# A change to a kernel

A Trainium2 kernel in Tile for eight cores. Each change is traced through the code before it is run; then its result is given, and at the end why.

## The inputs

From the reference program:

~~~python
D_MODEL = 1024
BATCH = 1
SEQ = 256
DEPTH = 4
N_MIXERS = 3
Q_BLOCK = 128
RMS_EPS = 1e-6
SB_HEADS = 16
SB_HEAD_DIM = D_MODEL // SB_HEADS
S5_GROUP = 16
S5_GROUPS = D_MODEL // S5_GROUP
S5_STATE = 64
S5_DT_MIN = 1e-3
S5_DT_MAX = 1e-1
MLA_HEADS = 16
MLA_NOPE = 64
MLA_ROPE = 32
MLA_V = 64
MLA_Q_RANK = 384
MLA_KV_RANK = 256
ROPE_THETA = 10000.0
D_FF = 2816
N_EXPERTS = 8
TOP_K = 2
D_FF_EXPERT = 1408
N_SB = (DEPTH + 2) // 3
N_S5 = (DEPTH + 1) // 3
N_MLA = DEPTH // 3
N_DENSE = (DEPTH + 1) // 2
N_MOE = DEPTH // 2
kernel_name = 'hybrid_stickbreak_s5_mla_moe_trunk'
~~~

The reference program's inputs, by name, type and shape, before any split over the cores:

~~~text
x: bfloat16 [1, 256, 1024]
norm_mix: bfloat16 [4, 1024]
norm_ffn: bfloat16 [4, 1024]
final_norm: bfloat16 [1024]
sb_w_qkv: bfloat16 [2, 1024, 3072]
sb_w_o: bfloat16 [2, 1024, 1024]
s5_lambda_re: bfloat16 [1, 64, 64]
s5_lambda_im: bfloat16 [1, 64, 64]
s5_log_dt: bfloat16 [1, 64]
s5_b_re: bfloat16 [1, 64, 64, 16]
s5_b_im: bfloat16 [1, 64, 64, 16]
s5_c_re: bfloat16 [1, 64, 16, 64]
s5_c_im: bfloat16 [1, 64, 16, 64]
s5_d: bfloat16 [1, 1024]
s5_w_glu: bfloat16 [1, 1024, 2048]
mla_w_in: bfloat16 [1, 1024, 672]
mla_q_norm: bfloat16 [1, 384]
mla_w_q_b: bfloat16 [1, 384, 1536]
mla_kv_norm: bfloat16 [1, 256]
mla_w_kv_b: bfloat16 [1, 256, 2048]
mla_w_o: bfloat16 [1, 1024, 1024]
ffn_w_gate_up: bfloat16 [2, 1024, 5632]
ffn_w_down: bfloat16 [2, 2816, 1024]
moe_w_router: bfloat16 [2, 1024, 8]
moe_b_router: bfloat16 [2, 8]
moe_w_gate_up: bfloat16 [2, 8, 1024, 2816]
moe_w_down: bfloat16 [2, 8, 1408, 1024]
~~~

## The kernel

This version passes the check below. Parts that the changes do not touch are left out, as marked.

~~~python
import math
import numpy as np
import ml_dtypes
import concourse.bass as bass
import concourse.tile as tile
from concourse import mybir
BF = mybir.dt.bfloat16
F32 = mybir.dt.float32
F16 = mybir.dt.float16
I32 = mybir.dt.int32
AF = mybir.ActivationFunctionType
OP = mybir.AluOpType
GROUPS = [list(range(8))]
# ... lines 14 to 16 left out
LNEXP, SILU, GELU = "natural_log_exp_and_others", "silu_and_others", "gelu_apprx_tanh_and_others"
# ... lines 18 to 46 left out
    cols["iota"] = np.tile(np.arange(1, 257, dtype=np.float32), (128, 1))
# ... lines 48 to 57 left out
    tau = np.concatenate([np.arange(9), [1], np.arange(7, -1, -1)]).astype(np.float32)
    off = np.concatenate([np.repeat(0.25, 9), [0.0], np.repeat(-0.25, 8)]).astype(np.float32)
    cols["tau"] = np.tile(tau, (128, 1))
# ... lines 61 to 63 left out
    ang = np.arange(256, dtype=np.float32)[:, None] * inv[None, :]
# ... lines 65 to 72 left out
class _Behind:
    def __init__(self, k, eng, after):
        self.k, self.eng, self.after = k, eng, after
    def __getattr__(self, name):
        f = getattr(self.eng, name)
        def g(*a, **kw):
            i = f(*a, **kw)
            self.k.dep(i, self.after, False)
            return i
        return g
class _K:
    def __init__(self, tc, ins, outs, stop=99):
        self.tc, self.nc, self.ins, self.outs, self.stop = tc, tc.nc, ins, outs, stop
        self.after = None
    def t(self, pool, shape, dt, name, tag=None, **kw):
        if name == "ffa":
            kw["bufs"] = 3
        if name in ("na", "L", "W", "ffs", "ffa32", "mqT", "mkT", "mlarr", "mlamx", "mlaP", "mlasm", "mlaPb", "mlaPT"):
            kw["bufs"] = 2
        return pool.tile(shape, dt, name=name, tag=tag or name, **kw)
    def ps(self, name):
        return self.psp.tile([128, 512], F32, name=name, tag="mm")
    def dep(self, inst, after, sync=True):
        cls = mybir.DependencyClass.Sync if sync else mybir.DependencyClass.NoSync
        self.tc.add_manual_dep(
            inst.ins, after.ins.name, mybir.DependencyInfo(cls, mybir.DependencyReason.DATA), reason="pace"
        )
    def rsqrt(self, out, in_, scale):
        self.nc.scalar.activation(out, in_, AF.Ln, scale=scale, bias=self.epst[0 : in_.shape[0], :])
        self.nc.scalar.activation(out, out, AF.Exp, scale=-0.5)
    def pre(self, name):
        return self.tc.keep_in_program_order(self.nc.scalar.preload_act_table_set(name))
    def load(self, out, in_):
        i = self.nc.sync.dma_start(out=out, in_=in_)
        if self.after is not None:
            self.dep(i, self.after)
        return i
    def exchange(self, dst, src, **kw):
        with self.tc.collective(replica_groups=GROUPS, shared_outs=[dst], sems=1) as cc:
            (recv,) = cc.sems
            inc = cc.remote_dma_broadcast_einops(dst, src, remote_sem=recv, **kw)
            self.xw = cc.wait_inc(recv, inc, acquire=[dst])
    def consts(self):
# ... lines 116 to 124 stand in the diff
            c[k] = T[:, o : o + v.shape[1]]
            o += v.shape[1]
        c["ident"] = c["ij"][:, 0:128]
        zz = self.t(cp, [128, 512], BF, "zero512")
        nc.vector.memset(zz[:], 0.0)
        c["zero512"], c["zeros"] = zz[:], zz[:, 0:128]
        on = self.t(cp, [128, 256], BF, "onesc")
        nc.gpsimd.memset(on[:, 0:128], 1.0)
        nc.gpsimd.memset(on[:, 128:256], -1.0)
        c["ones"], c["negones"] = on[:, 0:128], on[:, 128:256]
        of = self.t(cp, [1, 32], F32, "onesf")
        nc.gpsimd.memset(of[:], 1.0)
# ... lines 137 to 145 stand in the diff
        c["selw"] = sw[:]
        ff, rope, own = _const_f()
        arr = np.concatenate(list(ff.values()), 1).astype(np.float32)
        tf = nc.inline_tensor(arr, name="ctab_f")
        TF = self.t(cp, [128, arr.shape[1]], F32, "ctabf")
        self.load(TF[:], tf[:, :])
        o = 0
        for k, v in ff.items():
            c[k] = TF[:, o : o + v.shape[1]]
            o += v.shape[1]
    def consts3(self):
        nc, cp, c = self.nc, self.cp, self.c
        ff, rope, own = _const_f()
        rt = nc.inline_tensor(rope, name="ctab_rope")
        R = self.t(cp, [128, 512], F32, "rope")
# ... lines 161 to 163 left out
        self.ropeown = self.t(cp, [128, 64], F32, "ropeown")
        self.load(self.ropeown[64:96, :], ownt[bass.ds(self.pid, 1), :, :].rearrange("a p f -> (a p) f"))
        oht = nc.inline_tensor(np.eye(8, dtype=np.float32), name="ctab_oh")
        self.oneh = self.t(cp, [128, 8], F32, "oneh")
        self.load(self.oneh[:], oht[bass.ds(self.pid, 1), :].rearrange("a e -> (a e)").partition_broadcast(128))
    def warm(self, n, rhs):
        for _ in range(n):
            self.nc.tensor.matmul(
                self.wps[:, 0 : rhs.free_size()], lhsT=self.c["zeros"][0 : rhs.shape[0], :], rhs=rhs, start=True, stop=True
            )
    def pump(self, after, *closures):
        self.after = after
        for f in closures:
            f()
# ... lines 178 to 195 stand in the diff
        mm = nc.tensor.matmul(ps[:, 0:77], lhsT=self.gnat[:], rhs=self.c["ident"][0:77, 0:77], start=True, stop=True)
        self.dep(mm, self.pin, False)
        nc.vector.tensor_copy(self.g[:, 32:77], ps[:, 32:77])
    def gain(self, kind, l):
        o = {"mix": 8 * l, "ffn": 32 + 8 * l, "fin": 64}[kind]
        return self.g[:, o : o + 8]
    def start(self):
        nc, cp, ins, sp = self.nc, self.cp, self.ins, self.sp
# ... lines 204 to 228 stand in the diff
            ps = self.ps("htp")
            for j in range(2):
# ... lines 231 to 237 stand in the diff
            if k % 2:
# ... lines 239 to 246 stand in the diff
        ps = self.ps("xops")
        for k in range(8):
            mm = nc.tensor.matmul(
                ps[:, k * 32 : k * 32 + 32], lhsT=self.xo[:, k * 128 : k * 128 + 128], rhs=ident[0:32, 0:32], start=True, stop=True
# ... lines 251 to 253 left out
    def norm(self, g, f32=False, nxt=None):
        nc, sp = self.nc, self.sp
        x = self.x
        sq = self.t(sp, [128, 8, 32], BF, "sq")
        nc.vector.tensor_tensor(sq[:], x[:], x[:], op=OP.mult)
        xg = self.t(sp, [128, 8, 32], F32, "xg")
        nc.gpsimd.tensor_tensor(xg[:], x[:], g.unsqueeze(2).to_broadcast([128, 8, 32]), op=OP.mult)
        ps = self.ps("ssq")
        for k in range(8):
            nc.tensor.matmul(ps[:, 0:32], lhsT=self.c["ones"], rhs=sq[:, k, :], start=(k == 0), stop=(k == 7))
        self.warm(4, sq[:].rearrange("p k n -> p (k n)"))
        rs = self.t(sp, [128, 32], F32, "rs")
# ... lines 266 to 269 left out
        rb = rs[:].unsqueeze(1).to_broadcast([128, 8, 32])
        self.hop = nc.vector.tensor_tensor(h[:], xg[:], rb, op=OP.mult)
        if not f32:
            return h
# ... lines 274 to 279 stand in the diff
        self.exchange(
            hall[:].rearrange("p r k n -> p r (k n)"), h[:].rearrange("p k n -> p (k n)"), repeat="R p f -> S p R f"
        )
        return hall
    def reduce_add(self, pss, hook=None, warm=6):
        nc = self.nc
        part = self.t(self.hp, [128, 8, 8, 32], F16, "part")
        for j, ps in enumerate(pss):
            dst = part[:, :, 2 * j : 2 * j + 2, :].rearrange("p s k n -> p k s n")
            src = ps[:].rearrange("p (k s n) -> p k s n", k=2, s=8)
            if j % 2:
                nc.scalar.copy(dst, src)
            else:
                nc.vector.tensor_copy(dst, src)
# ... lines 294 to 307 stand in the diff
        nc = self.nc
        pss = []
        for j in range(4):
            ps = self.ps("opj")
            for q in range(2):
                m = 2 * j + q
                for i in range(nk):
                    mm = nc.tensor.matmul(
# ... lines 316 to 320 left out
                    )
# ... lines 322 to 328 stand in the diff
            self.pin = nc.tensor.matmul(
# ... lines 330 to 336 stand in the diff
                pt[:, b * 128 : b * 128 + 128], lhsT=vT[:, b * 128 : b * 128 + 128], rhs=self.c["ident"], start=True, stop=True
            )
# ... lines 339 to 345 stand in the diff
        kT = self.t(sp, [128, 256], F16, "kT")
        ps = self.ps("sbqk")
        for i in range(2):
            for k in range(8):
                m = nc.tensor.matmul(
                    ps[:, i * 256 : i * 256 + 256], lhsT=wq[:, k, i * 128 : i * 128 + 128], rhs=ht(k), start=(k == 0), stop=(k == 7)
# ... lines 352 to 360 stand in the diff
        L = [self.t(sp, [128, 384], F16, "L") for _ in R2]
        W = [self.t(sp, [128, 384], F16, "W") for _ in R2]
        na = [self.t(sp, [128, 384], F32, "na") for _ in R2]
        for hd in R2:
            nc.tensor.matmul(pz[hd][:, 0:384], lhsT=c["ident"], rhs=c["masksb"], start=True, stop=False)
# ... lines 366 to 383 left out
        po = self.ps("sbo")
        oT = self.t(sp, [128, 256], F16, "oT")
        for hd in R2:
            nc.tensor.matmul(po[hs[hd], 0:256], lhsT=v[:, 0, hs[hd]], rhs=W[hd][:, 0:256], start=True, stop=False)
# ... lines 388 to 395 stand in the diff
            ps = self.ps("ffg")
            for half in range(2):
                for k in range(8):
                    mm = nc.tensor.matmul(
                        ps[0:m, half * 256 : half * 256 + 256],
                        lhsT=gu[:, k, half * 352 + 128 * i : half * 352 + 128 * i + m],
                        rhs=hall[:, :, k, :],
                        start=(k == 0),
                        stop=(k == 7),
# ... lines 405 to 414 stand in the diff
        return self.out_proj([dn[0:m, i, :] for i, m in enumerate((128, 128, 96))], 3, acts)
    def moe(self, l, slot, pump, pump2):
# ... lines 417 to 447 stand in the diff
                nc.tensor.matmul(
                    pq[0:32, k * 128 : k * 128 + 128], lhsT=h[:, 4 * q + k, :], rhs=c["ident"], start=True, stop=True
                )
            if q:
# ... lines 452 to 503 stand in the diff
        for q in range(2):
            ps = self.ps("xs")
# ... lines 506 to 538 left out
            nc.tensor.matmul(pg[:, j * 128 : j * 128 + 128], lhsT=selg[:, j, :], rhs=c["ident"], start=True, stop=True)
        sgt = self.t(sp, [128, 256], F16, "selgt")
        nc.scalar.copy(sgt[:], pg[:, 0:256])
        dn = self.w[f"mdn{slot}"]
        y = self.t(self.hp, [128, 1024], F16, "moey", "recv")
        py = [self.ps("mdn") for _ in range(2)]
# ... lines 545 to 552 left out
        for q in range(4):
# ... lines 554 to 557 left out
            dst = part[:, :, 2 * q : 2 * q + 2, :].rearrange("p s k n -> p k s n")
            src = ps[:].rearrange("p (k s n) -> p k s n", k=2, s=8)
            if ch:
                V.tensor_tensor(dst, dst, src, op=OP.add)
            elif q % 2:
                self.act_last = nc.scalar.copy(dst, src)
            else:
# ... lines 565 to 571 stand in the diff
            ld(lam[:, 0, :], ins["s5_lambda_re"][0])
            ld(lam[:, 1, :], ins["s5_lambda_im"][0])
            ldt = T([128, 8], BF, "s5ldt")
            ld(ldt[:], ins["s5_log_dt"][0, :].partition_broadcast(128))
            b = T([128, 2, 8, 16], BF, "s5b")
            for i, nm in enumerate(("s5_b_re", "s5_b_im")):
                for q in range(2):
                    ld(b[64 * q : 64 * q + 64, i], ins[nm][0].rearrange("g p c -> p g c"))
            cn = T([128, 2, 64], BF, "s5cn")
            ld(cn[:, 0, :], ins["s5_c_re"][0].rearrange("g c p -> (g c) p"))
            ld(cn[:, 1, :], ins["s5_c_im"][0].rearrange("g c p -> (g c) p"))
            dn = T([8, 16], BF, "s5dn")
            ld(dn[:], ins["s5_d"][0, :].rearrange("(g c) -> g c", c=16))
            self.s5l = (T, lam, ldt, b, cn, dn)
# ... lines 586 to 601 stand in the diff
                    ps[:, 8 * i : 8 * i + 8], lhsT=lam2[:, i].rearrange("g a p -> g (a p)"), rhs=i8, start=True, stop=True
                )
                self.dep(mm, self.pin, False)
                nc.tensor.matmul(
                    ps[:, 64 + 128 * i : 192 + 128 * i],
                    lhsT=cn2[:, i].rearrange("g a p -> g (a p)"),
                    rhs=c["ident"],
                    start=True,
                    stop=True,
# ... lines 611 to 655 stand in the diff
            frac(ph[:], pht[:])
            self.s5a = (T, b, cc, ccn, dgd, lre, lim, ang, mag, m8, ph, frac)
    def s5_pre_b(self):
        nc, cp, ins, c = self.nc, self.cp, self.ins, self.c
        T, b, cc, ccn, dgd, lre, lim, ang, mag, m8, ph, frac = self.s5a
# ... lines 661 to 674 left out
        nc, cp, ins, c = self.nc, self.cp, self.ins, self.c
        T, b, cc, ccn, dgd, lre, lim, ang, mag, m8, ph, frac = self.s5a
# ... lines 677 to 780 left out
                    nc.tensor.matmul(ps[:, o : o + 128], lhsT=c["ident"], rhs=dgd[:, g, :], start=False, stop=True)
# ... lines 782 to 786 left out
    def s5(self, l, pump):
        nc, sp, c, V = self.nc, self.sp, self.c, self.nc.vector
# ... lines 789 to 792 left out
        py = self.ps("s5y")
# ... lines 794 to 807 left out
        fl = lambda a: a.rearrange("p g n -> p (g n)")
# ... lines 809 to 865 left out
        V.scalar_tensor_tensor(fl(m[:]), th[:], 1.0, pg[:, 0:256], op0=OP.add, op1=OP.mult)
        md = self.t(sp, [128, 8, 32], F16, "s5md")
        self.exchange(md[:], m[:], rearrange="R p S n -> S p R n")
# ... lines 869 to 875 stand in the diff
            for k in range(8):
# ... lines 877 to 879 left out
        for j in range(2):
            for k in range(8):
                nc.tensor.matmul(
# ... lines 883 to 885 left out
                    start=(k == 0),
# ... lines 887 to 893 stand in the diff
        pn = self.ps("mlan")
        for j in range(5):
            o = 0 if j < 3 else 32
            nc.tensor.matmul(pn[:, o : o + 32], lhsT=c["ones"], rhs=sq[:, j, :], start=(j in (0, 3)), stop=(j in (2, 4)))
        gq = self.g[:, 72:77]
        V.tensor_tensor(cc[:], cc[:], gq.unsqueeze(2).to_broadcast([128, 5, 32]), op=OP.mult)
        rs = self.t(sp, [128, 64], F32, "mlars")
        self.rsqrt(rs[:], pn[:, 0:64], 1.0)
        pay = self.mlapay
        V.tensor_tensor(pay[:, 0:3, :], cc[:, 0:3], rs[:, 0:32].unsqueeze(1).to_broadcast([128, 3, 32]), op=OP.mult)
# ... lines 904 to 910 stand in the diff
        wq, wqs, wkv, wo = self.w["wqb"], self.w["wqsw"], self.w["wkvb"], self.w["mlao"]
        rope = c["rope"].rearrange("p (a n) -> p a n", a=2)
        tr = lambda j: call[:, :, j, :].rearrange("p r n -> p n r")
        scale = 96.0 ** -0.5
        R2 = range(2)
        hs = [slice(64 * hd, 64 * hd + 64) for hd in R2]
        qT = [self.t(sp, [128, 256], F16, "mqT") for _ in R2]
        kT = [self.t(sp, [128, 256], F16, "mkT") for _ in R2]
        pq, pS, P, Pb, PT, sm = [], [], [], [], [], []
# ... lines 920 to 942 left out
            nc.tensor.matmul(p_[:, 0:384], lhsT=c["ident"], rhs=c["maskml"], start=True, stop=False)
# ... lines 944 to 983 left out
    def weights(self):
# ... lines 985 to 1000 stand in the diff
                self.load(
                    a[:, :, i * 352 : i * 352 + 352],
                    ins["ffn_w_gate_up"][s, :, bass.ds(pid * 352 + i * 2816, 352)].rearrange("(k p) c -> p k c", p=128),
                )
            b = T([128, 3, 1024], f"dn{s}", tag="dn")
# ... lines 1006 to 1016 stand in the diff
            nc.gpsimd.tensor_copy(bf[:], b[:])
            w[f"router{s}"], w[f"rbias{s}"] = f, bf
# ... lines 1019 to 1049 left out
        def moeg(s, k0, k1):
            gu = w.setdefault(f"mgu{s}", [])
            for k in range(k0, k1):
                a = self.mp.tile([128, 2816], BF, name=f"mgu{s}_{k}", tag=f"mgu{k}")
                for i in range(2):
                    self.load(
                        a[:, i * 1408 : i * 1408 + 1408],
                        ins["moe_w_gate_up"][s, 0, k * 128 : k * 128 + 128, i * 1408 : i * 1408 + 1408],
                    )
                gu.append(a)
        def moed(s, i0, i1):
# ... lines 1061 to 1063 left out
            for i in range(i0, i1, 2):
                e = min(i + 2, i1)
                self.load(b[:, i:e, :], ins["moe_w_down"][s, 0, i * 128 : e * 128, :].rearrange("(k p) c -> p k c", p=128))
# ... lines 1067 to 1084 stand in the diff
    def build(self):
        tc, nc = self.tc, self.nc
        self.pid = nc.sync.partition_id()
        with (
# ... lines 1089 to 1092 left out
            tc.sbuf_pool(name="hp", bufs=1) as self.hp,
            tc.psum_pool(name="psp", bufs=7) as self.psp,
# ... lines 1095 to 1105 stand in the diff
            nc.gpsimd.memset(self.zs[:], 0.0)
# ... lines 1107 to 1117 stand in the diff
                    self.s5_pre_a()
                    self.dep(self.pre(SILU), self.magop, False)
                    self.s5_pre_b()
                    self.pre(LNEXP)
# ... lines 1122 to 1133 stand in the diff
    def rest(self):
        early = self.wp
        with self.tc.sbuf_pool(name="late", bufs=1) as late:
# ... lines 1137 to 1145 left out
            if self.stop > 4:
# ... lines 1147 to 1153 stand in the diff
            if self.stop > 7:
# ... lines 1155 to 1162 stand in the diff
~~~

## The check

Each version is built for the chip and then run in the instruction-level simulator with its race detector on. The run must end, and the outputs must be finite and agree with the reference within bounds. A version can fail by a data race, a semaphore race, a deadlock, NaN or inf, wrong values, a read of memory that it has not written, or a refusal by the build. The simulator fills memory that was never written with NaN and refuses most reads of bytes that still belong to an earlier tile. Tile gives a tile its slot at its first write; tiles of one tag take their slots in the order in which the code first writes them, while other ready work may be reordered; a deadlock over slots is found when the kernel is built.

## Change 1, to the kernel above

~~~diff
--- before.py
+++ after.py
@@ -116,9 +116,10 @@
         nc, cp = self.nc, self.cp
         bfc = _const_bf()
         arr = np.concatenate(list(bfc.values()), 1).astype(ml_dtypes.bfloat16)
-        tb = nc.inline_tensor(arr, name="ctab_bf")
-        T = self.t(cp, [128, arr.shape[1]], BF, "ctab")
-        nc.scalar.dma_start(out=T[:], in_=tb[:, :])
+        t0 = nc.inline_tensor(np.ascontiguousarray(arr[:, 0:256]), name="ctab_id")
+        self.tb = nc.inline_tensor(np.ascontiguousarray(arr[:, 256:]), name="ctab_bf")
+        T = self.ctab = self.t(cp, [128, arr.shape[1]], BF, "ctab")
+        nc.scalar.dma_start(out=T[:, 0:256], in_=t0[:, :])
         o = 0
         self.c = c = {}
         for k, v in bfc.items():
@@ -137,9 +138,7 @@
         c["onesf"] = of[:]
     def consts2(self):
         nc, cp, c = self.nc, self.cp, self.c
-        idf = self.t(cp, [128, 128], F32, "identf")
-        nc.gpsimd.tensor_copy(idf[:], c["ident"])
-        c["identf"] = idf[:]
+        self.load(self.ctab[:, 256:], self.tb[:, :])
         sw = self.t(cp, [128, 8, 240], BF, "selw")
         nc.gpsimd.memset(sw[:], 0.0)
         nc.gpsimd.tensor_copy(sw[:, :, 112:128], c["ident"].rearrange("p (s c) -> p s c", s=8))
@@ -178,18 +177,18 @@
         self.after = None
     def gains(self):
         nc, cp, ins = self.nc, self.cp, self.ins
-        nat = self.t(cp, [77, 128], BF, "gnat")
-        L = lambda o, i: nc.scalar.dma_start(out=o, in_=i)
-        L(nat[0:32, :], ins["norm_mix"][:, :].rearrange("l (k p) -> (l k) p", p=128))
+        nat = self.gnat = self.t(cp, [77, 128], BF, "gnat")
+        nc.scalar.dma_start(out=nat[0:32, :], in_=ins["norm_mix"][:, :].rearrange("l (k p) -> (l k) p", p=128))
+        ps = self.ps("gps")
+        self.g = self.t(cp, [128, 77], F32, "gains")
+        nc.tensor.matmul(ps[:, 0:32], lhsT=nat[0:32, :], rhs=self.c["ident"][0:32, 0:32], start=True, stop=True)
+        nc.vector.tensor_copy(self.g[:, 0:32], ps[:, 0:32])
+    def gain_loads(self):
+        nat, ins = self.gnat, self.ins
         self.load(nat[32:64, :], ins["norm_ffn"][:, :].rearrange("l (k p) -> (l k) p", p=128))
         self.load(nat[64:72, :], ins["final_norm"][:].rearrange("(k p) -> k p", p=128))
         self.load(nat[72:75, :], ins["mla_q_norm"][0, :].rearrange("(k p) -> k p", p=128))
         self.load(nat[75:77, :], ins["mla_kv_norm"][0, :].rearrange("(k p) -> k p", p=128))
-        ps = self.ps("gps")
-        self.g = self.t(cp, [128, 77], F32, "gains")
-        nc.tensor.matmul(ps[:, 0:32], lhsT=nat[0:32, :], rhs=self.c["ident"][0:32, 0:32], start=True, stop=True)
-        nc.vector.tensor_copy(self.g[:, 0:32], ps[:, 0:32])
-        self.gnat = nat
     def gains2(self):
         nc = self.nc
         ps = self.ps("gps")
@@ -204,25 +203,24 @@
         big = self.t(self.mp, [128, 11, 1024], BF, "xbig", "mdn")
         xt, junk, xo = big[:, 0:2, :], big[:, 4:6, :], big[0:32, 6, :]
         xn = ins["x"][0, :, :].rearrange("(j p) d -> p j d", p=128)
-        self.load(xt[:, 0, :], xn[:, 0, :])
-        nc.scalar.dma_start(out=xt[:, 1, :], in_=xn[:, 1, :])
+        for j in range(2):
+            self.load(xt[:, j, :], xn[:, j, :])
         self.consts()
-        self.sbw(0)
         self.gains()
+        self.pre(LNEXP)
+        self.sbw(0, 0)
+        self.consts2()
+        self.sbw(0, 1)
         xr = ins["x"][0, :, :].rearrange("(n r) d -> r n d", r=8)
         self.load(xo, xr[bass.ds(self.pid, 1), :, :].rearrange("a n d -> (a n) d"))
         ident = self.c["ident"]
         ss = self.t(sp, [128, 2], F32, "ss0")
-        self.warm(11, self.c["zero512"])
-        nc.scalar.activation(junk[:, 1, :], xt[:, 1, :], AF.Square, accum_out=ss[:, 1:2])
+        self.warm(7, self.c["zero512"])
         nc.vector.scalar_tensor_tensor(
             junk[:, 0, :], xt[:, 0, :], 1.0, xt[:, 0, :], op0=OP.mult, op1=OP.mult, accum_out=ss[:, 0:1]
         )
+        nc.scalar.activation(junk[:, 1, :], xt[:, 1, :], AF.Square, accum_out=ss[:, 1:2])
         rs = self.t(sp, [128, 2], F32, "rs0")
-        self.rsqrt(rs[:], ss[:], 1.0 / 1024)
-        dg = self.t(sp, [128, 2, 128], F16, "diag0")
-        for j in range(2):
-            nc.vector.tensor_scalar(dg[:, j, :], ident, rs[:, j : j + 1], None, op0=OP.mult)
         hall = self.t(self.hp, [128, 8, 256], F16, "hall")
         g = self.gain("mix", 0)
         for k in range(8):
@@ -231,7 +229,7 @@
                 nc.tensor.matmul(
                     ps[:, j * 128 : j * 128 + 128],
                     lhsT=xt[:, j, k * 128 : k * 128 + 128],
-                    rhs=dg[:, j, :],
+                    rhs=ident,
                     start=True,
                     stop=True,
                 )
@@ -239,8 +237,23 @@
                 nc.scalar.activation(hall[:, k, :], ps[:, 0:256], AF.Copy, scale=g[:, k : k + 1])
             else:
                 nc.vector.tensor_scalar(hall[:, k, :], ps[:, 0:256], g[:, k : k + 1], None, op0=OP.mult)
+            if k == 3:
+                self.rsqrt(rs[:], ss[:], 1.0 / 1024)
+        dg = self.t(sp, [128, 2, 128], F16, "diag0")
+        for j in range(2):
+            nc.vector.tensor_scalar(dg[:, j, :], ident, rs[:, j : j + 1], None, op0=OP.mult)
+        self.dg0 = dg
         self.xo = xo
         return lambda k: hall[:, k, :]
+    def start_scale(self):
+        nc = self.nc
+        ps = self.ps("rs0b")
+        nc.tensor.matmul(
+            ps[:, 0:256], lhsT=self.c["ones"], rhs=self.dg0[:].rearrange("p j t -> p (j t)"), start=True, stop=True
+        )
+        rsb = self.t(self.sp, [128, 256], F32, "rs0b")
+        nc.scalar.copy(rsb[:], ps[:, 0:256])
+        return rsb[:]
     def own_residual(self):
         nc, cp, ident = self.nc, self.cp, self.c["ident"]
         self.x = self.t(cp, [128, 8, 32], F32, "xT")
@@ -274,6 +287,38 @@
         hf = self.t(sp, [128, 8, 32], F32, "hf")
         nc.vector.tensor_tensor(hf[:], xg[:], rb, op=OP.mult)
         return h, hf
+    def late_norm(self, g, nxt=None):
+        nc, sp = self.nc, self.sp
+        x = self.x
+        xg = self.t(sp, [128, 8, 32], F16, "h")
+        self.hop = nc.vector.tensor_tensor(xg[:], x[:], g.unsqueeze(2).to_broadcast([128, 8, 32]), op=OP.mult)
+        sq = self.t(sp, [128, 8, 32], BF, "sq")
+        nc.scalar.activation(sq[:], x[:], AF.Square)
+        ps = self.ps("ssq")
+        for k in range(8):
+            nc.tensor.matmul(ps[:, 0:32], lhsT=self.c["ones"], rhs=sq[:, k, :], start=(k == 0), stop=(k == 7))
+        rs = self.t(sp, [128, 32], F32, "rs")
+        self.rsqrt(rs[:], ps[:, 0:32], 1.0 / 1024)
+        if nxt is not None:
+            self.pre(nxt)
+        return xg, rs
+    def late_gather(self, g, nxt=None):
+        xg, rs = self.late_norm(g, nxt)
+        hall = self.t(self.hp, [128, 8, 8, 32], F16, "hall")
+        rall = self.t(self.hp, [128, 8, 32], F32, "rall")
+        self.warm(8, xg[:].rearrange("p k n -> p (k n)"))
+        self.exchange2(
+            (hall[:].rearrange("p r k n -> p r (k n)"), xg[:].rearrange("p k n -> p (k n)"), dict(repeat="R p f -> S p R f")),
+            (rall[:], rs[:], dict(repeat="R p f -> S p R f")),
+        )
+        return hall, rall
+    def exchange2(self, *xs):
+        with self.tc.collective(replica_groups=GROUPS, shared_outs=[x[0] for x in xs], sems=len(xs)) as cc:
+            incs = [
+                cc.remote_dma_broadcast_einops(dst, src, remote_sem=sem, **kw) for (dst, src, kw), sem in zip(xs, cc.sems)
+            ]
+            for (dst, _, _), sem, inc in zip(xs, cc.sems, incs):
+                self.xw = cc.wait_inc(sem, inc, acquire=[dst])
     def gather(self, h, kk=8):
         hall = self.t(self.hp, [128, 8, kk, 32], F16, "hall")
         self.warm(9, h[:].rearrange("p k n -> p (k n)"))
@@ -294,14 +339,16 @@
         if hook is not None:
             hook()
         self.reduce_part(part, warm)
-    def reduce_part(self, part, warm=6):
+    def reduce_part(self, part, warm=6, table=None):
         nc = self.nc
         recv = self.t(self.hp, [128, 8, 256], F16, "recv")
         self.exchange(recv[:], part[:].rearrange("p s k n -> p s (k n)"), rearrange="R p S f -> S p R f")
         self.warm(warm, part[:].rearrange("p s k n -> p (s k n)")[:, 0:512])
         ps = self.ps("rsum")
         for r in range(8):
-            nc.tensor.matmul(ps[:, 0:256], lhsT=self.c["ident"], rhs=recv[:, r, :], start=(r == 0), stop=(r == 7))
+            mm = nc.tensor.matmul(ps[:, 0:256], lhsT=self.c["ident"], rhs=recv[:, r, :], start=(r == 0), stop=(r == 7))
+            if r == 0 and table is not None:
+                self.dep(self.pre(table), mm)
         xf = self.x[:].rearrange("p k n -> p (k n)")
         nc.vector.tensor_tensor(xf, xf, ps[:, 0:256], op=OP.add)
     def out_proj(self, w, nk, rhs):
@@ -322,7 +369,7 @@
             pss.append(ps)
         self.last_mm = mm
         return pss
-    def values(self, pairs):
+    def values(self, pairs, scale=None):
         nc, sp = self.nc, self.sp
         ps = self.ps("vT")
         for i, (w, r) in enumerate(pairs):
@@ -330,7 +377,10 @@
                 ps[:, 0:256], lhsT=w, rhs=r, start=(i == 0), stop=(i == len(pairs) - 1)
             )
         vT = self.t(sp, [128, 256], F16, "vTs")
-        nc.scalar.copy(vT[:], ps[:, 0:256])
+        if scale is None:
+            nc.scalar.copy(vT[:], ps[:, 0:256])
+        else:
+            nc.vector.tensor_tensor(self.tv(vT[:], scale), self.tv(ps[:, 0:256], scale), scale, op=OP.mult)
         pt = self.ps("vt2")
         for b in range(2):
             nc.tensor.matmul(
@@ -339,7 +389,9 @@
         v = self.t(sp, [128, 2, 128], F16, "v")
         nc.vector.tensor_copy(v[:].rearrange("p b d -> p (b d)"), pt[:, 0:256])
         return v
-    def sb(self, ht, slot, pump):
+    def tv(self, a, scale):
+        return a if len(scale.shape) == 2 else a.rearrange("p (n r) -> p n r", r=8)
+    def sb(self, ht, scale, slot, pump):
         nc, sp, c = self.nc, self.sp, self.c
         wq, wo = self.w[f"sbqkv{slot}"], self.w[f"sbo{slot}"]
         qT = self.t(sp, [128, 256], F16, "qT")
@@ -352,9 +404,13 @@
                 )
                 if i == k == 0:
                     self.pump(m, *pump)
-        nc.scalar.activation(qT[:], ps[:, 0:256], AF.Copy, scale=0.125)
-        nc.vector.tensor_copy(kT[:], ps[:, 256:512])
-        v = self.values([(wq[:, k, 256:384], ht(k)) for k in range(8)])
+        if scale is None:
+            scale = self.start_scale()
+        nc.vector.scalar_tensor_tensor(
+            self.tv(qT[:], scale), self.tv(ps[:, 0:256], scale), 0.125, scale, op0=OP.mult, op1=OP.mult
+        )
+        nc.vector.tensor_tensor(self.tv(kT[:], scale), self.tv(ps[:, 256:512], scale), scale, op=OP.mult)
+        v = self.values([(wq[:, k, 256:384], ht(k)) for k in range(8)], scale)
         hs = [slice(64 * hd, 64 * hd + 64) for hd in range(2)]
         R2 = range(2)
         pz = [self.ps("sbz") for _ in R2]
@@ -388,8 +444,9 @@
             nc.tensor.matmul(po[hs[hd], 128:256], lhsT=v[:, 1, hs[hd]], rhs=W[hd][:, 256:384], start=False, stop=True)
         nc.vector.tensor_copy(oT[:], po[:, 0:256])
         return self.out_proj([wo[:]], 1, [oT[:].rearrange("p (n r) -> p r n", r=8)])
-    def ffn(self, hall, slot, pump):
+    def ffn(self, hall, rall, slot, pump):
         nc, sp = self.nc, self.sp
+        rv = rall[:].rearrange("p r n -> p (r n)")
         gu, dn = self.w[f"gu{slot}"], self.w[f"dn{slot}"]
         acts = []
         for i, m in enumerate((128, 128, 96)):
@@ -405,10 +462,14 @@
                     )
                     if i == half == k == 0:
                         self.pump(mm, *pump)
-            s = self.t(sp, [128, 256], F32, "ffs")
-            nc.scalar.activation(s[0:m], ps[0:m, 0:256], AF.Silu)
+            t = self.t(sp, [128, 256], F32, "ffs")
+            nc.vector.tensor_tensor(t[0:m], ps[0:m, 0:256], rv[0:m], op=OP.mult)
+            s = self.t(sp, [128, 256], F16, "vTs")
+            nc.scalar.activation(s[0:m], t[0:m], AF.Silu)
+            u = self.t(sp, [128, 256], F16, "qT")
+            nc.vector.tensor_tensor(u[0:m], ps[0:m, 256:512], rv[0:m], op=OP.mult)
             a = self.t(sp, [128, 256], F16, "ffa")
-            fm = nc.vector.tensor_tensor(a[0:m], ps[0:m, 256:512], s[0:m], op=OP.mult)
+            fm = nc.vector.tensor_tensor(a[0:m], u[0:m], s[0:m], op=OP.mult)
             self.ffm = getattr(self, "ffm", []) + [fm]
             acts.append(a[0:m])
         self.pre(LNEXP)
@@ -417,31 +478,22 @@
         nc, sp, c, V = self.nc, self.sp, self.c, self.nc.vector
         x, g = self.x, self.gain("ffn", l)
         fl = lambda a: a.rearrange("p k n -> p (k n)")
+        h = self.t(sp, [128, 8, 32], F16, "h")
+        V.tensor_tensor(h[:], x[:], g.unsqueeze(2).to_broadcast([128, 8, 32]), op=OP.mult)
         sq = self.t(sp, [128, 8, 32], BF, "sq")
-        V.tensor_tensor(sq[:], x[:], x[:], op=OP.mult)
-        xg = self.t(sp, [128, 8, 32], F32, "xg")
-        nc.gpsimd.tensor_tensor(xg[:], x[:], g.unsqueeze(2).to_broadcast([128, 8, 32]), op=OP.mult)
+        nc.scalar.activation(sq[:], x[:], AF.Square)
+        wr = self.w[f"router{slot}"]
+        pl = self.ps("rt")
+        for k in range(8):
+            nc.tensor.matmul(pl[0:32, 0:8], lhsT=x[:, k, :], rhs=wr[:, k, :], start=(k == 0), stop=(k == 7))
         pt = self.ps("ssqt")
         for k in range(8):
             nc.tensor.matmul(pt[0:32, 0:1], lhsT=sq[:, k, :], rhs=c["ones"][:, 0:1], start=(k == 0), stop=(k == 7))
-        ps = self.ps("ssq")
-        for k in range(8):
-            nc.tensor.matmul(ps[:, 0:32], lhsT=c["ones"], rhs=sq[:, k, :], start=(k == 0), stop=(k == 7))
         rt = self.t(sp, [32, 1], F32, "rst")
-        rs = self.t(sp, [128, 32], F32, "rs")
-        nc.scalar.activation(rt[:], pt[0:32, 0:1], AF.Ln, scale=1.0 / 1024, bias=self.epst[0:32, :])
-        nc.scalar.activation(rs[:], ps[:, 0:32], AF.Ln, scale=1.0 / 1024, bias=self.epst[:, :])
-        nc.scalar.activation(rt[:], rt[:], AF.Exp, scale=-0.5)
-        nc.scalar.activation(rs[:], rs[:], AF.Exp, scale=-0.5)
-        wr = self.w[f"router{slot}"]
-        pl = self.ps("rt")
-        for k in range(8):
-            nc.tensor.matmul(pl[0:32, 0:8], lhsT=xg[:, k, :], rhs=wr[:, k, :], start=(k == 0), stop=(k == 7))
-        h = self.t(sp, [128, 8, 32], F16, "h")
-        V.tensor_tensor(h[:], xg[:], rs[:].unsqueeze(1).to_broadcast([128, 8, 32]), op=OP.mult)
+        self.rsqrt(rt[:], pt[0:32, 0:1], 1.0 / 1024)
         lg = self.t(sp, [32, 8], F32, "lg")
         V.scalar_tensor_tensor(lg[:], pl[0:32, 0:8], rt[:], self.w[f"rbias{slot}"][:], op0=OP.mult, op1=OP.add)
-        ht = self.t(sp, [32, 1032], F16, "ht")
+        ht = self.t(sp, [32, 1024], F16, "ht")
         for q in range(2):
             pq = self.ps("http")
             for k in range(4):
@@ -452,52 +504,53 @@
                 nc.scalar.copy(ht[:, 512:1024], pq[0:32, :])
             else:
                 V.tensor_copy(ht[:, 0:512], pq[0:32, :])
+        pay = self.t(sp, [32, 8, 4], F32, "rpay")
         top = self.t(sp, [32, 8], F32, "top")
         V.max(top[:], lg[:])
         nv = self.t(sp, [32, 1], F32, "rnv")
         V.tensor_scalar(nv[:], top[:, 0:1], -1.0, None, op0=OP.mult)
         ex = self.t(sp, [32, 8], F32, "rex")
         nc.scalar.activation(ex[:], lg[:], AF.Exp, bias=nv[:])
-        pm = self.t(sp, [32, 8], F32, "rpm")
+        V.tensor_copy(pay[:, :, 2], rt[:].to_broadcast([32, 8]))
         rsum = self.t(sp, [32, 1], F32, "rrs")
-        V.scalar_tensor_tensor(pm[:], lg[:], top[:, 1:2], ex[:], op0=OP.is_ge, op1=OP.mult, accum_out=rsum[:])
-        V.reciprocal(rsum[:], rsum[:])
-        V.tensor_scalar(ht[:, 1024:1032], pm[:], rsum[:], None, op0=OP.mult)
+        V.scalar_tensor_tensor(pay[:, :, 0], lg[:], top[:, 1:2], ex[:], op0=OP.is_ge, op1=OP.mult, accum_out=rsum[:])
+        V.tensor_copy(pay[:, :, 1], rsum[:].to_broadcast([32, 8]))
         self.pre(SILU)
-        hall = self.t(self.hp, [128, 2, 1032], F16, "hall")
-        self.exchange(hall[:], ht[:], repeat="R (j p) f -> S (R p) j f", sizes=dict(p=16))
-        self.warm(10, fl(h[:]))
-        gall = self.t(sp, [128, 2, 8], F32, "gall")
-        V.tensor_tensor(gall[:], hall[:, :, 1024:1032], self.oneh[:].unsqueeze(1).to_broadcast([128, 2, 8]), op=OP.mult)
+        hall = self.t(self.hp, [128, 2, 1024], F16, "hall")
+        gr = self.t(self.hp, [128, 2, 4], F32, "rall")
+        self.exchange2(
+            (hall[:], ht[:], dict(repeat="R (j p) f -> S (R p) j f", sizes=dict(p=16))),
+            (gr[:], pay[:], dict(rearrange="R (j p) S f -> S (R p) j f", sizes=dict(p=16))),
+        )
+        self.warm(16, fl(h[:]))
+        m = self.t(sp, [128, 2], BF, "gm")
+        V.tensor_scalar(m[:], gr[:, :, 0], 0.0, None, op0=OP.is_gt)
         ge = self.t(sp, [128, 2], F32, "ge")
-        V.tensor_reduce(ge[:], gall[:], axis=mybir.AxisListType.X, op=OP.add)
-        m = self.t(sp, [128, 2], BF, "gm")
-        V.tensor_scalar(m[:], ge[:], 0.0, None, op0=OP.is_gt)
         pc = self.ps("cnt")
         nc.tensor.matmul(pc[:, 0:2], lhsT=c["triu"], rhs=m[:], start=True, stop=False)
         nc.tensor.matmul(pc[:, 1:2], lhsT=c["ones"], rhs=m[:, 0:1], start=False, stop=True)
         cm = self.t(sp, [128, 2], F32, "gcm")
         V.tensor_tensor(cm[:], pc[:, 0:2], m[:], op=OP.mult)
+        V.tensor_tensor(ge[:], gr[:, :, 0], gr[:, :, 1], op=OP.divide)
         pn = self.ps("cntn")
         for j in range(2):
             nc.tensor.matmul(pn[0:1, 0:1], lhsT=c["ones"][:, 0:1], rhs=m[:, j : j + 1], start=(j == 0), stop=(j == 1))
         part = self.t(self.hp, [128, 8, 8, 32], F16, "part")
-        self.moe_chunk(slot, 0, hall, cm, ge, part, pump, pump2)
+        self.moe_chunk(slot, 0, hall, cm, ge, gr, part, pump, pump2)
         ci = self.t(sp, [1, 1], I32, "gci")
         V.tensor_copy(ci[:], pn[0:1, 0:1])
         E = mybir.EngineType
         n = nc.values_load(ci[0:1, 0:1], engines=[E.PE, E.DVE, E.Activation, E.Pool], min_val=0, max_val=256)
         with self.tc.If(n > 128, preferred_fallthrough_block=False):
-            self.moe_chunk(slot, 1, hall, cm, ge, part, (), ())
-        self.dep(nc.scalar.preload_act_table_set(LNEXP), self.act_last, False)
-        self.reduce_part(part)
-    def moe_chunk(self, slot, ch, hall, cm, ge, part, pump, pump2):
+            self.moe_chunk(slot, 1, hall, cm, ge, gr, part, (), ())
+        self.reduce_part(part, 0, LNEXP)
+    def moe_chunk(self, slot, ch, hall, cm, ge, gr, part, pump, pump2):
         nc, sp, c, V = self.nc, self.sp, self.c, self.nc.vector
         iota = c["iota"][:, 128 * ch : 128 * ch + 128]
         sel = self.t(sp, [128, 2, 128], F16, "sel")
         selg = self.t(sp, [128, 2, 128], F16, "selg")
         for j in range(2):
-            V.tensor_scalar(sel[:, j, :], iota, cm[:, j : j + 1], None, op0=OP.is_equal)
+            V.tensor_scalar(sel[:, j, :], iota, cm[:, j : j + 1], gr[:, j, 2:3], op0=OP.is_equal, op1=OP.mult)
         for j in range(2):
             nc.gpsimd.tensor_scalar(selg[:, j, :], iota, cm[:, j : j + 1], ge[:, j : j + 1], op0=OP.is_equal, op1=OP.mult)
         xs = self.t(self.hp, [128, 8, 128], F16, "xsel")
@@ -565,7 +618,12 @@
                 V.tensor_copy(dst, src)
     def s5_loads(self, pp):
         nc, cp, ins, c = self.nc, self.cp, self.ins, self.c
-        ld = lambda o, i: nc.gpsimd.dma_start(out=o, in_=i)
+        first = []
+        def ld(o, i):
+            d = nc.gpsimd.dma_start(out=o, in_=i)
+            if not first:
+                self.dep(d, self.after)
+            first.append(d)
         if True:
             T = lambda shape, dt, name: pp.tile(shape, dt, name=name)
             lam = T([8, 2, 64], BF, "s5lam")
@@ -586,16 +644,17 @@
     def s5_pre_a(self):
         nc, cp, ins, c = self.nc, self.cp, self.ins, self.c
         T, lam, ldt, b, cn, dn = self.s5l
+        V, A = _Behind(self, nc.vector, self.pin), _Behind(self, nc.scalar, self.pin)
         if True:
             i8 = c["ident"][0:8, 0:8]
             lam2 = T([8, 2, 2, 64], BF, "s5lam2")
-            nc.vector.tensor_copy(lam2[:, :, 0, :], lam[:])
-            nc.vector.tensor_copy(lam2[:, :, 1, :], lam[:])
+            V.tensor_copy(lam2[:, :, 0, :], lam[:])
+            V.tensor_copy(lam2[:, :, 1, :], lam[:])
             cn2 = T([128, 2, 2, 64], BF, "s5cn2")
-            nc.vector.tensor_copy(cn2[:, :, 0, :], cn[:])
-            nc.vector.tensor_copy(cn2[:, :, 1, :], cn[:])
+            V.tensor_copy(cn2[:, :, 0, :], cn[:])
+            V.tensor_copy(cn2[:, :, 1, :], cn[:])
             dn2 = T([8, 8, 16], BF, "s5dn2")
-            nc.vector.tensor_copy(dn2[:], dn[:].unsqueeze(1).to_broadcast([8, 8, 16]))
+            V.tensor_copy(dn2[:], dn[:].unsqueeze(1).to_broadcast([8, 8, 16]))
             ps = self.ps("s5p0")
             for i in range(2):
                 mm = nc.tensor.matmul(
@@ -611,45 +670,45 @@
                 )
             nc.tensor.matmul(ps[:, 16:24], lhsT=dn2[:].rearrange("g s c -> g (s c)"), rhs=i8, start=True, stop=True)
             sm = T([128, 24], F32, "s5sm")
-            nc.vector.tensor_copy(sm[:], ps[:, 0:24])
+            V.tensor_copy(sm[:], ps[:, 0:24])
             cc = T([128, 2, 8, 16], F32, "s5cc")
-            nc.scalar.mul(cc[:].rearrange("p i g c -> p (i g c)"), ps[:, 64:320], 1.0 / 16)
+            A.mul(cc[:].rearrange("p i g c -> p (i g c)"), ps[:, 64:320], 1.0 / 16)
             ccn = T([128, 2, 8, 16], F32, "s5ccn")
-            nc.scalar.mul(ccn[:].rearrange("p i g c -> p (i g c)"), ps[:, 64:320], -1.0 / 16)
+            A.mul(ccn[:].rearrange("p i g c -> p (i g c)"), ps[:, 64:320], -1.0 / 16)
             dgd = T([128, 8, 128], F16, "s5dgd")
             for g in range(8):
-                nc.scalar.activation(dgd[:, g, :], c["ident"], AF.Copy, scale=sm[:, 16 + g : 17 + g])
+                A.activation(dgd[:, g, :], c["ident"], AF.Copy, scale=sm[:, 16 + g : 17 + g])
             lre, lim, dsc = sm[:, 0:8], sm[:, 8:16], sm[:, 16:24]
             dt = T([128, 8], F32, "s5dt")
-            nc.scalar.activation(dt[:], ldt[:], AF.Exp)
+            A.activation(dt[:], ldt[:], AF.Exp)
             magl = T([128, 8], F32, "s5magl")
-            nc.vector.tensor_tensor(magl[:], lre, dt[:], op=OP.mult)
+            V.tensor_tensor(magl[:], lre, dt[:], op=OP.mult)
             f1 = T([128, 8], F32, "s5f1")
-            nc.vector.tensor_tensor(f1[:], lim, dt[:], op=OP.mult)
-            nc.vector.tensor_scalar(f1[:], f1[:], 1.0 / (2 * math.pi), None, op0=OP.mult)
+            V.tensor_tensor(f1[:], lim, dt[:], op=OP.mult)
+            V.tensor_scalar(f1[:], f1[:], 1.0 / (2 * math.pi), None, op0=OP.mult)
             MAGIC = 12582912.0
             def frac(a, tmp):
-                nc.vector.tensor_scalar(tmp, a, MAGIC, None, op0=OP.add)
-                nc.vector.tensor_scalar(tmp, tmp, MAGIC, None, op0=OP.subtract)
-                nc.vector.tensor_tensor(a, a, tmp, op=OP.subtract)
+                V.tensor_scalar(tmp, a, MAGIC, None, op0=OP.add)
+                V.tensor_scalar(tmp, tmp, MAGIC, None, op0=OP.subtract)
+                V.tensor_tensor(a, a, tmp, op=OP.subtract)
             t8 = T([128, 8], F32, "s5t8")
             frac(f1[:], t8[:])
             ang = T([128, 8, 18], F32, "s5ang")
             tmp = T([128, 8, 18], F32, "s5tmp")
             tau = c["tau"].unsqueeze(1).to_broadcast([128, 8, 18])
-            nc.vector.tensor_tensor(ang[:], f1[:].unsqueeze(2).to_broadcast([128, 8, 18]), tau, op=OP.mult)
-            nc.vector.tensor_tensor(ang[:], ang[:], c["off"].unsqueeze(1).to_broadcast([128, 8, 18]), op=OP.add)
+            V.tensor_tensor(ang[:], f1[:].unsqueeze(2).to_broadcast([128, 8, 18]), tau, op=OP.mult)
+            V.tensor_tensor(ang[:], ang[:], c["off"].unsqueeze(1).to_broadcast([128, 8, 18]), op=OP.add)
             frac(ang[:], tmp[:])
             mag = T([128, 8, 18], F32, "s5mag")
-            nc.vector.tensor_tensor(mag[:], magl[:].unsqueeze(2).to_broadcast([128, 8, 18]), tau, op=OP.mult)
-            self.magop = nc.scalar.activation(mag[:], mag[:], AF.Exp)
+            V.tensor_tensor(mag[:], magl[:].unsqueeze(2).to_broadcast([128, 8, 18]), tau, op=OP.mult)
+            self.magop = A.activation(mag[:], mag[:], AF.Exp)
             m8 = T([128, 8], F32, "s5m8")
-            nc.scalar.activation(m8[:], magl[:], AF.Exp, scale=8.0)
+            A.activation(m8[:], magl[:], AF.Exp, scale=8.0)
             ph = T([128, 8, 32], F32, "s5ph")
             f8 = T([128, 8], F32, "s5f8")
-            nc.vector.tensor_scalar(f8[:], f1[:], 8.0, None, op0=OP.mult)
+            V.tensor_scalar(f8[:], f1[:], 8.0, None, op0=OP.mult)
             frac(f8[:], t8[:])
-            nc.vector.tensor_tensor(
+            V.tensor_tensor(
                 ph[:], f8[:].unsqueeze(2).to_broadcast([128, 8, 32]), c["niota"].unsqueeze(1).to_broadcast([128, 8, 32]), op=OP.mult
             )
             pht = T([128, 8, 32], F32, "s5pht")
@@ -869,7 +928,7 @@
         V.scalar_tensor_tensor(self.x[:], md[:], 0.5, self.x[:], op0=OP.mult, op1=OP.add)
     def mla(self, l, pump):
         nc, sp, c, V = self.nc, self.sp, self.c, self.nc.vector
-        h = self.norm(self.gain("mix", l))
+        h, rx = self.late_norm(self.gain("mix", l))
         win, wsw = self.w["win"], self.w["winsw"]
         ps = self.ps("mlac")
         for j in range(5):
@@ -887,7 +946,13 @@
                     stop=(k == 7),
                 )
         cc = self.t(sp, [128, 5, 32], F32, "mlacc")
-        V.tensor_copy(cc[:].rearrange("p j n -> p (j n)"), ps[:, 0:160])
+        rope1 = self.t(sp, [128, 2, 32], F32, "mlar0")
+        V.tensor_tensor(
+            rope1[64:96], self.ropeown[64:96, :].rearrange("p (a n) -> p a n", a=2), rx[64:96, :].unsqueeze(1).to_broadcast([32, 2, 32]), op=OP.mult
+        )
+        V.tensor_tensor(
+            cc[:], ps[:, 0:160].rearrange("p (j n) -> p j n", j=5), rx[:].unsqueeze(1).to_broadcast([128, 5, 32]), op=OP.mult
+        )
         sq = self.t(sp, [128, 5, 32], BF, "mlasq")
         V.scalar_tensor_tensor(sq[:, 0:3], cc[:, 0:3], 1.0 / 384, cc[:, 0:3], op0=OP.mult, op1=OP.mult)
         V.scalar_tensor_tensor(sq[:, 3:5], cc[:, 3:5], 1.0 / 256, cc[:, 3:5], op0=OP.mult, op1=OP.mult)
@@ -904,7 +969,7 @@
         V.tensor_tensor(pay[:, 3:5, :], cc[:, 3:5], rs[:, 32:64].unsqueeze(1).to_broadcast([128, 2, 32]), op=OP.mult)
         r1 = self.t(sp, [128, 2, 32], F32, "mlar1")
         V.tensor_tensor(
-            r1[64:96].rearrange("p a n -> p (a n)"), ps[64:96, 160:224], self.ropeown[64:96, :], op=OP.mult
+            r1[64:96].rearrange("p a n -> p (a n)"), ps[64:96, 160:224], rope1[64:96].rearrange("p a n -> p (a n)"), op=OP.mult
         )
         V.tensor_tensor(pay[64:96, 5, :], r1[64:96, 0, :], r1[64:96, 1, :], op=OP.add)
         call = self.gather(pay, 6)
@@ -985,16 +1050,17 @@
         nc, ins, pid = self.nc, self.ins, self.pid
         self.w = w = {}
         T = lambda shape, name, dt=BF, tag=None: self.wp.tile(shape, dt, name=name, tag=tag or name)
-        def sbw(s):
-            a = T([128, 8, 384], f"sbqkv{s}", tag="sbqkv")
-            for i in range(3):
-                self.load(
-                    a[:, :, i * 128 : i * 128 + 128],
-                    ins["sb_w_qkv"][s, :, bass.ds(pid * 128 + i * 1024, 128)].rearrange("(k p) c -> p k c", p=128),
-                )
-            b = T([128, 1024], f"sbo{s}", tag="sbo")
-            self.load(b[:], ins["sb_w_o"][s])
-            w[f"sbqkv{s}"], w[f"sbo{s}"] = a, b
+        def sbw(s, part=None):
+            if part in (None, 0):
+                a = w[f"sbqkv{s}"] = T([128, 8, 384], f"sbqkv{s}", tag="sbqkv")
+                for i in range(3):
+                    self.load(
+                        a[:, :, i * 128 : i * 128 + 128],
+                        ins["sb_w_qkv"][s, :, bass.ds(pid * 128 + i * 1024, 128)].rearrange("(k p) c -> p k c", p=128),
+                    )
+            if part in (None, 1):
+                b = w[f"sbo{s}"] = T([128, 1024], f"sbo{s}", tag="sbo")
+                self.load(b[:], ins["sb_w_o"][s])
         def ffw(s):
             a = T([128, 8, 704], f"gu{s}", tag="gu")
             for i in range(2):
@@ -1006,11 +1072,12 @@
             for i, m in enumerate((128, 128, 96)):
                 self.load(b[0:m, i, :], ins["ffn_w_down"][s, 128 * i : 128 * i + m, :])
             w[f"gu{s}"], w[f"dn{s}"] = a, b
-        def router(s):
+        def router(s, l):
             a = T([128, 8, 8], f"routerb{s}")
             self.load(a[:], ins["moe_w_router"][s].rearrange("(k p) e -> p k e", p=128))
             f = T([128, 8, 8], f"router{s}", F32)
-            nc.gpsimd.tensor_copy(f[:], a[:])
+            g = self.gain("ffn", l).unsqueeze(2).to_broadcast([128, 8, 8])
+            nc.gpsimd.tensor_tensor(f[:], a[:], g, op=OP.mult)
             b = T([32, 8], f"rbiasb{s}")
             self.load(b[:], ins["moe_b_router"][s, :].partition_broadcast(32))
             bf = T([32, 8], f"rbias{s}", F32)
@@ -1067,18 +1134,30 @@
         self.sbw, self.ffw, self.router, self.glu, self.mlaw, self.moeg, self.moed = sbw, ffw, router, glu, mla, moeg, moed
     def finish(self):
         nc, sp, c = self.nc, self.sp, self.c
-        h = self.norm(self.gain("fin", 0))
+        x, g = self.x, self.gain("fin", 0)
+        h = self.t(sp, [128, 8, 32], F16, "h")
         if self.stop < 8:
-            nc.vector.tensor_copy(h[:], self.x[:])
+            nc.vector.tensor_copy(h[:], x[:])
+        else:
+            nc.vector.tensor_tensor(h[:], x[:], g.unsqueeze(2).to_broadcast([128, 8, 32]), op=OP.mult)
+        sq = self.t(sp, [128, 8, 32], BF, "sq")
+        nc.scalar.activation(sq[:], x[:], AF.Square)
+        pt = self.ps("ssqt")
+        for k in range(8):
+            nc.tensor.matmul(pt[0:32, 0:1], lhsT=sq[:, k, :], rhs=c["ones"][:, 0:1], start=(k == 0), stop=(k == 7))
+        rt = self.t(sp, [32, 1], F32, "rst")
+        self.rsqrt(rt[:], pt[0:32, 0:1], 1.0 / 1024)
+        if self.stop < 8:
+            nc.vector.memset(rt[:], 1.0)
         ot = self.t(sp, [32, 1024], BF, "ot")
         for j in range(2):
             ps = self.ps("fin")
             for k in range(4):
                 nc.tensor.matmul(ps[0:32, k * 128 : k * 128 + 128], lhsT=h[:, 4 * j + k, :], rhs=c["ident"], start=True, stop=True)
             if j:
-                nc.scalar.copy(ot[:, 512:1024], ps[0:32, :])
+                nc.scalar.activation(ot[:, 512:1024], ps[0:32, :], AF.Copy, scale=rt[:])
             else:
-                nc.vector.tensor_copy(ot[:, 0:512], ps[0:32, :])
+                nc.vector.tensor_scalar(ot[:, 0:512], ps[0:32, :], rt[:], None, op0=OP.mult)
         oall = self.t(self.mp, [32, 8, 1024], BF, "oall", "mdn")
         self.exchange(oall[:], ot[:], repeat="R p f -> S p R f")
         nc.sync.dma_start(out=self.outs[0][0].rearrange("(n r) d -> n r d", r=8), in_=oall[:])
@@ -1095,11 +1174,10 @@
         ):
             self.epst = self.t(self.cp, [128, 1], F32, "epst")
             nc.vector.memset(self.epst[:], EPS)
-            self.pre(LNEXP)
             self.wps = self.psp.tile([128, 512], F32, name="wps", tag="warm", bufs=1)
             self.weights()
             ht = self.start()
-            self.consts2()
+            self.gain_loads()
             self.zc = self.t(self.cp, [128, 8, 33], F16, "zc")
             self.zs = self.t(self.cp, [128, 8, 33], F16, "zs")
             nc.gpsimd.memset(self.zc[:], 0.0)
@@ -1107,11 +1185,10 @@
             self.mlapay = self.t(self.cp, [128, 6, 32], F16, "mlapay")
             nc.gpsimd.memset(self.mlapay[:], 0.0)
             with tc.tile_pool(name="s5pre", bufs=1) as pp:
-                self.s5_loads(pp)
                 self.ffw(0)
                 self.glu()
                 self.moeg(0, 0, 1)
-                pss = self.sb(ht, 0, ())
+                pss = self.sb(ht, None, 0, [lambda: self.s5_loads(pp)])
                 self.own_residual()
                 self.gains2()
                 def s5ab():
@@ -1122,12 +1199,11 @@
                 self.reduce_add(pss, s5ab)
                 f = lambda fn, *a: (lambda: fn(*a))
                 if self.stop > 1:
-                    h = self.norm(self.gain("ffn", 0), nxt=SILU)
+                    hall, rall = self.late_gather(self.gain("ffn", 0), nxt=SILU)
                     self.pin = self.hop
-                    hall = self.gather(h)
                     self.ffn_x = self.xw
                     pss = self.ffn(
-                        hall, 0, [f(self.moeg, 0, 1, 6), f(self.router, 0), f(self.router, 1), self.consts3]
+                        hall, rall, 0, [f(self.moeg, 0, 1, 6), f(self.router, 0, 1), f(self.router, 1, 3), self.consts3]
                     )
                     self.reduce_add(pss, self.s5_pre_c, 0)
             self.rest()
@@ -1147,7 +1223,7 @@
                 self.reduce_add(self.mla(2, [f(self.ffw, 1), f(self.sbw, 1)]))
             if self.stop > 5:
                 self.reduce_add(
-                    self.ffn(self.gather(self.norm(self.gain("ffn", 2), nxt=SILU)), 1, [f(self.moeg, 1, 0, 4)])
+                    self.ffn(*self.late_gather(self.gain("ffn", 2), nxt=SILU), 1, [f(self.moeg, 1, 0, 4)])
                 )
             if self.stop > 6:
                 self.reduce_add(self.sb_l3())
@@ -1155,8 +1231,8 @@
                 self.moe(3, 1, [f(self.moed, 1, 0, 11)], [])
             self.finish()
     def sb_l3(self):
-        hall = self.gather(self.norm(self.gain("mix", 3)))
+        hall, rall = self.late_gather(self.gain("mix", 3))
         ht = lambda k: hall[:, :, k, :].rearrange("p r n -> p n r")
-        return self.sb(ht, 1, [lambda: self.moeg(1, 4, 8)])
+        return self.sb(ht, rall[:].rearrange("p r n -> p n r"), 1, [lambda: self.moeg(1, 4, 8)])
 def kernel(tc, ins, outs):
     _K(tc, ins, outs).build()
~~~

### Trace

1. Diff inventory, in order.
   - `consts`: the bf16 table is split; `T[:, 0:256]` loads on the scalar queue.
   - `consts2`: the remaining columns load through `self.load`; `identf` goes.
   - `gains` / `gain_loads`: `gnat` rows 32:77 load later.
   - `start`: plain `ident` transposes, `dg0` built afterwards; `start_scale` is new (PSUM tag "mm", tile `rs0b`).
   - `late_norm`, `late_gather`, `exchange2`: new `rall` in `hp`, two receive semaphores.
   - `reduce_part`: table preload tied to the first matmul.
   - `values`, `sb`, `ffn`: multiply by the late scale; `ffn` reuses tags `vTs` and `qT`.
   - `moe`: `ht` shrinks to [32, 1024]; new `pay` [32, 8, 4] F32 and `gr` [128, 2, 4] F32 under tag `rall`; `moe_chunk` takes `gr`.
   - `s5_loads`, `s5_pre_a`: a dependency on the first DMA, `_Behind` wrappers.
   - `mla`: `rope1`, `cc` scaled by `rx`. `weights`: split `sbw`, gain folded into `router`. `finish`: `rt` applied at evacuation. `build`: call order.

2. Constant split. Is `ident` inside the first 256 columns when `gains` reads it? `c["ident"] = c["ij"][:, 0:128]`, and the position of "ij" in the table is in left-out lines. The new tensor's name `ctab_id` fits, but that is not proof. Everything past 256 is written by `self.load(self.ctab[:, 256:], self.tb[:, :])` inside `start`, before `sb` reads `masksb`. Readers of `identf` among the left-out lines cannot be seen; none is printed.

3. Gains. `gains` writes `g[:, 0:32]`, and `start` reads `g[:, 0:8]`. `gain_loads` runs after `start` and fills rows 32:64, 64:72, 72:75 and 75:77, which covers all 77. `gains2` then reads `self.gnat[:]`, after `sb`. `router(0, 1)` reads columns 40:48 and `router(1, 3)` columns 56:64, both during the ffn pump, so `g[:, 32:77]` is already written.

4. First layer scale. For k = 0 the two matmuls write columns 0:128 and 128:256 of one bank; k = 3 also issues `rsqrt` on `ss`, whose two columns both have accumulating writers above; k = 7 ends the loop. `dg` then reads `rs`. `start_scale` computes ones.T @ dg, so each output partition holds rs[t] at column j*128+t. `hall` uses the same token order from `"(j p) d -> p j d"`. One bank receives 256 fp32 = 1024 bytes. The DVE products in `sb` take one PSUM input and one SBUF input, which satisfies the limit of one PSUM tensor input that the Trainium skill's PSUM page gives.

5. Layer 3 scale. `rall` is [128, 8, 32], rearranged to [128, 32, 8]; `tv` turns 256 columns into "p n r". `ht` also yields "p n r". Column n*8+r therefore meets the rstd of core r, row n, which agrees.

6. `exchange2` semaphores. Could one count satisfy the other's wait? `sems=len(xs)` gives two, and `zip(xs, cc.sems)` sends each payload with its own; each `wait_inc` acquires its own `dst`. Both destinations appear in `shared_outs`. The counts cannot mix.

7. `ffn`. `rv` has order (r n), as does `hall[:, :, k, :]`. For i = 0 m = 128, for i = 2 m = 96. `t`, `s`, `u` and `a` are written on 0:m and read on 0:m. `vTs` and `qT` are [128, 256] F16 as in `sb`, whose readers precede `ffn` in code order.

8. `s5_loads` now runs inside `pump`, where `self.after` is the first matmul, so `self.dep(d, self.after)` has a target. `_Behind` uses `self.pin`, set in `values` before the `reduce_add` hook runs `s5_pre_a`. Every target is earlier in the trace, so no cycle forms. `magop` still gets the instruction, since `g` returns `i`.

9. `mla`. `rope1[64:96]` reads `ropeown[64:96]`, loaded by `consts3`, and `rx[64:96]`; the result multiplies `ps[64:96, 160:224]`. The other `rope1` rows are neither written nor read. `cc` is 5 x 32 columns of the bank. `finish` scales [32, 512] halves by `rt` [32, 1], written before.

10. `moe` arithmetic. `h` = x*g without rstd; `pl` = x times the gain-folded router, and `lg` multiplies by `rt`. `sel` takes two F32 pointer scalars, `cm` and `gr[:, j, 2:3]`, of one dtype as the Trainium skill's Vector page requires. `ge` divides column 0 by column 1. The row order "(R p) j" is the same for `hall` and `gr`.

11. `moe` payload, byte by byte. `pay = self.t(sp, [32, 8, 4], F32, "rpay")` is 8*4*4 = 128 bytes per partition. The writers are:
   - `V.tensor_copy(pay[:, :, 2], ...)`;
   - `V.scalar_tensor_tensor(pay[:, :, 0], ...)`;
   - `V.tensor_copy(pay[:, :, 1], ...)`.

   Between the tile and the exchange all lines are printed. Is there a writer of `pay[:, :, 3]`? None; there is no memset either, unlike `mlapay`, which is zeroed whole before its partial writes.

12. Who reads that column? `(gr[:], pay[:], dict(rearrange="R (j p) S f -> S (R p) j f", ...))` sends the whole tile with f = 4. For S = 0 it moves bytes 0:16 of each partition, of which 12:16 have no writer; for S = 3 bytes 60:64; for S = 7 bytes 124:128. Eight words on each of 32 partitions are read unwritten. No later compute reads `gr[:, :, 3]`, so values need not go wrong, but the DMA's source read itself covers bytes this tile never wrote. In the first `moe` call they hold NaN filling or an earlier owner's bytes; in the second, `rpay` is a fresh tile over the earlier contents. No schedule supplies the write.

13. `reduce_part(part, 0, LNEXP)`: the preload waits for the r = 0 matmul, which waits for `recv`; neither needs the preload. No cycle.

14. Weighing. Layout, scale and semaphores agree on the printed lines. The one fault found is the unwritten fourth word of `pay`, read by the exchange on every schedule in the first `moe`. It is expected to appear as a read of unwritten memory rather than as wrong numbers; doubt remains only over whether a pure data move of an unused word is checked.

Verdict before the run: it reads memory that it has not written, or goes out of bounds (chance of passing: 32 in 100).

### Result

The version read memory that it had not written, or went out of bounds.

~~~text
concourse.bass_interp.WorkerFailure: Worker process crashed during simulation: 1 (exit code 1), 2 (exit code 1), 3 (exit code 1), 4 (exit code 1), 5 (exit code 1), 6 (exit code 1), 7 (exit code 1), 8 (exit code 1)
Worker 1 raised RuntimeError: Attempt to read data for sbuf tensor rpay_1055 (id: 146) accessed memory that's partially uninitialized
(The other workers' errors are in this exception's `raised`, and on stderr.)
~~~

## Trying a fix

Steps 11 and 12 found this fault. The message's `rpay_1055` is the `pay` tile that `moe` names "rpay", and "partially uninitialized" fits column 3, the only one without a writer. A repair can give that column a value before `exchange2` sends it.

~~~diff
--- before.py
+++ after.py
@@ -506,4 +506,5 @@
                 V.tensor_copy(ht[:, 0:512], pq[0:32, :])
         pay = self.t(sp, [32, 8, 4], F32, "rpay")
+        V.memset(pay[:], 0.0)
         top = self.t(sp, [32, 8], F32, "top")
         V.max(top[:], lg[:])
~~~

The memset writes all 128 bytes of each partition before the three column writes, which Tile orders after it, so the exchange reads only written words in both `moe` calls. Payload size, semaphore counts and space stay as they were. The memset depends on no other tile's data. The remaining risk is a second fault later in the first `moe`, in layer 2 or 3 or in `finish`, which the crash kept from showing. Chance of passing: 83 in 100.

The patched version stopped with an error in the simulator.

~~~text
concourse.bass_interp.WorkerFailure: Worker process crashed during simulation: 1 (exit code 1), 2 (exit code 1), 3 (exit code 1), 4 (exit code 1), 5 (exit code 1), 6 (exit code 1), 7 (exit code 1)
Worker 1 raised NotImplementedError: DVE TensorTensor out=[dt.float32@ge_1094_set:[[2, 128], [1, 2]]] in=[dt.float32@rall_1069_set:[[8, 128], [4, 2]], dt.float32@rall_1069_set+1:[[8, 128], [4, 2]]] op=AluOpType.divide  update:S[DVE_88]++1 layer=timed_kernel: divide has no VectorE implementation on trn2 (neuron-cc rejects it); use GpSimd
(The other workers' errors are in this exception's `raised`, and on stderr.)
~~~

### A second try, on top of the first

The first fault is gone: the exchange no longer stops on `rpay`, and another fault that it hid now shows. The message names a Vector TensorTensor with op divide, output `ge_1094` and both inputs in `rall_1069`, at offsets 0 and 1 with step 4. Tile `gr` has tag `rall`, so this is `V.tensor_tensor(ge[:], gr[:, :, 0], gr[:, :, 1], op=OP.divide)`, added by change 1. The message says that divide has no Vector implementation on trn2. Step 10 took the division as sound arithmetic without asking whether the engine has the operation. The repair has to supply the same quotient through supported operations. The old code normalised with `V.reciprocal` and a multiplication. Using that pair on the received columns keeps the normalisation after the exchange, as the change intends. No other printed line uses `OP.divide`.

~~~diff
--- before.py
+++ after.py
@@ -533,5 +533,6 @@
         cm = self.t(sp, [128, 2], F32, "gcm")
         V.tensor_tensor(cm[:], pc[:, 0:2], m[:], op=OP.mult)
-        V.tensor_tensor(ge[:], gr[:, :, 0], gr[:, :, 1], op=OP.divide)
+        V.reciprocal(ge[:], gr[:, :, 1])
+        V.tensor_tensor(ge[:], gr[:, :, 0], ge[:], op=OP.mult)
         pn = self.ps("cntn")
         for j in range(2):
~~~

Column 1 holds a sum that includes the largest logit's exponential, about 1, so the reciprocal is finite. The product is written to `ge` before `moe_chunk` reads it, and Tile orders the two Vector operations through `ge`. No new tile, slot or semaphore is needed. The risk left is a further hidden fault after this line, such as in `moe_chunk`, layer 3 or `finish`, or a rounding difference beyond the bounds. Chance of passing: 84 in 100.

The patched version passed the check.

The pass confirms that the memset and the reciprocal pair together meet the check; the second run had already shown the `rpay` refusal gone. The patched version was not run on a chip. Both hunks cure their faults and keep the change: every word sent has a writer, and the unsupported operation is gone. They cost a memset and one more Vector operation; the padding word is still sent. Clearing `pay[:, :, 3]` alone would also do.

## Why change 1 failed

Two rules decide the case. The first, from the check, refuses most reads of memory that was never written, and the send of a whole tile here is such a read even for a word that no one uses. Before the change the gates travelled in `ht[:, 1024:1032]`, which was written in full, so nothing was padded.

The second comes from the simulator's message: on trn2 the Vector engine has no implementation of a tensor-by-tensor divide. Before the change `V.reciprocal(rsum[:], rsum[:])` and a multiplication did this work ahead of the exchange, and change 1 moved it behind the exchange as `OP.divide`. The send stopped the run first and so hid it.

On a chip the push would carry stale words into `gr[:, :, 3]`, and no printed line reads that column: `moe_chunk` takes `gr[:, j, 2:3]`, and `ge` and `m` take columns 0 and 1. By the printed code only the checker objects to the first fault (not run on a chip). The second is different: by the message, neuron-cc rejects the divide.

The trace in hindsight. Steps 11 and 12 decided the first fault, and their count of gaps holds. The result settles the doubt left in step 14, "whether a pure data move of an unused word is checked": it is refused. Step 10 looked at the divide without asking whether the engine has the operation, and the run after the first try shows that it mattered: the version would have failed there even with a full payload. Step 2 rested on left-out lines for the place of "ij" and said so.

To carry over. When a change adds a payload tile that is filled column by column and sent whole, count the written columns against the declared last dimension; a padding column that no one uses is still read by the send. When it brings in a new operation, ask also whether the engine named has it, since the first failure can hide the second.
